# A change to a kernel

A Trainium2 kernel in raw Bass. Each change is traced through the code before it is run; then its result is given, and at the end why.

## The inputs

From the reference program:

~~~python
D_MODEL = 1024
BATCH = 1
SEQ = 512
DEPTH = 1
HEAD_DIM = 128
N_HEADS = D_MODEL // HEAD_DIM
GDN_HEADS = N_HEADS // 2
NSA_HEADS = N_HEADS - GDN_HEADS
GDN_WIDTH = GDN_HEADS * HEAD_DIM
NSA_WIDTH = NSA_HEADS * HEAD_DIM
GDN_CONV = 4
GDN_CHUNK = 64
CMP_BLOCK = 32
CMP_STRIDE = 16
SEL_BLOCK = 64
N_SELECT = 16
WINDOW = 512
Q_BLOCK = 128
D_FF = 2816
FFN_CONV = 3
N_GATES = 3
IN_SPLITS = (GDN_WIDTH, GDN_WIDTH, GDN_WIDTH, GDN_WIDTH, GDN_HEADS, GDN_HEADS,
             NSA_WIDTH, HEAD_DIM, HEAD_DIM, HEAD_DIM, HEAD_DIM, HEAD_DIM, HEAD_DIM,
             N_GATES * NSA_HEADS)
N_IN = 4 * GDN_WIDTH + 2 * GDN_HEADS + NSA_WIDTH + 6 * HEAD_DIM + N_GATES * NSA_HEADS
EPS = 1e-6
NEG_INF = -1e30
FORCE_BONUS = 1e4
CHUNK = 64
N_META = 16
META_PAD = (CHUNK - N_META % CHUNK) % CHUNK
RMS_EPS = 1e-6
GLA_HEADS = 4
GLA_DK = D_MODEL // 8
GLA_DV = D_MODEL // 4
GLA_GATE_RANK = 16
GLA_GATE_NORM = 16.0
GLA_QK = GLA_HEADS * GLA_DK
GLA_VW = GLA_HEADS * GLA_DV
def setup_inputs(seed=0):
    out = dict(first_inputs(seed))
    for name, value in second_inputs(seed + 1).items():
        if name != "x":
            out[name + "_2"] = value
    return out
def setup_inputs(seed=0):
    import zlib
    import numpy as np
    out = dict(_drawn_inputs(seed))
    spreads = {}
    factors = {'norm1_w': 4.274,
     'gdn_out_norm_w': 5.154,
     'nsa_q_norm_w': 8.0,
     'nsa_k_norm_cmp': 29.367,
     'nsa_k_norm_slc': 8.0,
     'nsa_k_norm_win': 8.0,
     'cmp_k_pos': 8.0,
     'cmp_v_pos': 61.259,
     'norm2_w': 3.692,
     'ffn_conv_b': 3.82,
     'gla_b_gate_2': 2.83,
     'gla_norm_w_2': 98.561,
     'ssd_d_2': 200.0,
     'ssd_norm_w_2': 182.304,
     'ln_final_w_2': 22.825,
     'ln_mix_w_2': 3.583,
     'ssd_conv_b_2': 32.753,
     'ln_ffn_w_2': 64.0}
    for name, (base, spread) in spreads.items():
        noise = np.random.default_rng([zlib.crc32(name.encode()), seed]).standard_normal(out[name].shape)
        drawn = base * np.exp(spread * noise) if base else spread * noise
        out[name] = __import__('jax').numpy.asarray(drawn.astype(out[name].dtype))
    for name, factor in factors.items():
        out[name] = (out[name] * factor).astype(out[name].dtype)
    return out
~~~

## The kernel

This version passes the check below. Parts that the changes do not touch are left out, as marked.

~~~python
import concourse.bass as bass
from concourse import mybir
from contextlib import ExitStack
F32 = mybir.dt.float32
R32 = mybir.dt.float32r
U32 = mybir.dt.uint32
ALU = mybir.AluOpType
ACT = mybir.ActivationFunctionType
AX = mybir.AxisListType
M, A_, S_ = ALU.mult, ALU.add, ALU.subtract
NEG = -1e30
EPS = 1e-6
class Mark:
    def __init__(self, name, sem, base):
        self.name, self.sem, self.base = name, sem, base
# ... lines 16 to 18 left out
    def wait_ge(self, mark, v):
        v += mark.base
        if v > self.met.get(mark.sem.name, 0):
            self.e.wait_ge(mark.sem, v)
            self.met[mark.sem.name] = v
    def then_inc(self, ins, mark):
        ins.then_inc(mark.sem, 1)
        self.sent[mark.name] = self.sent.get(mark.name, 0) + 1
        self.end = (mark, self.sent[mark.name])
    def settle(self):
        self.wait_ge(*self.end)
CHAINS = [
    [("ada_w", 2), ("w1", 24), ("at_s", 48), ("kV_mm", 3), ("ff", 68), ("qk_mm", 12), ("glo_mm", 2), ("vt_mm", 16),
     ("gk_t", 4), ("up_mm", 8), ("dt_mm", 1), ("x_mm", 48), ("gb_mm", 8), ("usk", 12), ("us", 8), ("w2", 8),
     ("wq_mm", 16), ("sco_mm", 16), ("u_t", 128), ("v_mm", 63), ("vd", 8)],
    [("ada", 22), ("G_mm", 5), ("vm_mm", 4), ("gkd_mm", 4), ("t_mm", 16), ("ijw_mm", 4)],
    [("cmp_h", 4), ("tm_mm", 5), ("g0_mm", 26), ("co_mm", 4), ("gS0_mm", 4), ("dt_c", 2), ("dt_e", 1), ("z_mm", 32),
     ("ab_mm", 112)],
    [("u_mm", 15), ("at_t", 48), ("go_mm", 4), ("gat_mm", 4), ("tM_mm", 4)],
    [("u_all", 15), ("g1_mm", 26), ("wS_mm", 3), ("ga_mm", 16), ("tB_mm", 4)],
    [("me_mm", 1), ("cmp2", 2), ("dc_mm", 2), ("g2_mm", 26), ("go_all", 4), ("gS_mm", 16), ("tBm_mm", 4)],
    [("at_pv", 16), ("go_mm2", 8), ("ss_mm", 32)],
    [("g3_mm", 26), ("gsq_mm", 4), ("cb_mm", 4)],
    [("gall", 4), ("sg_mm", 16)],
    [("scv", 1), ("st_sq", 40)],
    [("hi", 32), ("sco", 16), ("ge_u", 128)],
# ... lines 45 to 56 left out
    [("ada_sum", 22), ("go_rc", 4), ("r1", 8), ("fc", 44), ("qk_v", 8), ("glo", 2), ("G", 5), ("vm", 4), ("gk_m",
     4), ("om", 8), ("up", 8), ("raw0", 2), ("dt_v", 2), ("ctm", 8), ("gm", 8), ("r2", 8), ("pq", 16), ("seld", 8),
# ... lines 59 to 75 left out
class Sems:
    def __init__(self, nc, ctx):
        self.made = {}
        for row in CHAINS:
            sem, base = ctx.enter_context(nc.semaphore(row[0][0])), 0
# ... lines 81 to 99 left out
def together(*gens):
    for _ in weave(*gens):
# ... lines 102 to 121 left out
def flat(ap):
    return ap.rearrange("p a b -> p (a b)")
# ... lines 124 to 128 left out
def const_array():
# ... lines 130 to 154 left out
    return np.concatenate([a.astype(np.float32) for _, a in parts], axis=1)
# ... lines 156 to 162 left out
def build(nc, D, shapes):
    with ExitStack() as ctx:
        _build(nc, D, ctx)
def _plan():
    plan = []
    def want(name, lo, hi, n, parts=True):
        for i in range(lo, hi):
            plan.append((name, i, n, parts))
# ... lines 171 to 202 left out
    for g in range(4):
        want("xs2", 2 * g, 2 * g + 2, 2048)
        want("bc2", g, g + 1, 2048)
        want("z2", 2 * g, 2 * g + 2, 2048)
    want("gateb", 0, 4, 2048)
# ... lines 208 to 214 stand in the diff
def _build(nc, D, ctx):
    s = Sems(nc, ctx)
    def sb(name, shape, dt=F32, c=ctx):
        return c.enter_context(nc.sbuf_tensor(name, shape, dt))
    cst = sb("cst", [128, D["consts"].shape[1]])
    C = {k: cst[:, o:o + n] for k, (o, n) in CONST.items()}
    cols = sb("cols", [128, D["cols"].shape[1]])
    cc = {k: cols[:, o:o + n] for k, (o, n) in COLS.items()}
# ... lines 223 to 238 left out
    bank = [ctx.enter_context(nc.psum_tensor(f"bank{i}", [128, 512], F32)) for i in range(8)]
# ... lines 240 to 246 left out
    sd_ = nc.dram_tensor("score_spill", (4, 128, 2048), F32).ap()
    gd_ = nc.dram_tensor("gelu_spill", (64, 128, 2, ND), F32).ap()
    wd_ = nc.dram_tensor("weight_spill", (7, 64, 128, 2, 64), F32).ap()
    def norm_bufs(i, c):
        return ([sb(f"nt{j}_{i}", [128, 512], F32, c) for j in range(2)],
                [sb(f"nq{j}_{i}", [128, 512], F32, c) for j in range(3)],
# ... lines 253 to 302 left out
    with ExitStack() as ar:
        oT = sb("oT", [128, 8, 512], F32, ar)
        qk = sb("qk", [128, 8, 512], F32, ar)
        with ExitStack() as am:
# ... lines 307 to 311 left out
            msk = sb("msk", [128, 1024], U32, am)
# ... lines 313 to 326 left out
    lt, ltm = flat(oT[:, 0:4, :]), oT[:, 4, 0:64]
    g2w = oT[0:16, 5, :]
    glo = flat(oT[:, 6:8, :])[0:16, 0:528]
    ya = qk
    with ExitStack() as ar:
# ... lines 332 to 364 left out
        ysl = [sb(f"ysl{j}", [128, 2, 512], R32, ar) for j in range(3)]
        ya2 = sb("ya2", [128, 8, 512], F32, ar)
        mt = [sb(f"mt{j}", [128, 512], F32, ar) for j in range(3)]
        nb[3] = norm_bufs(3, ar)
        sb("up_to_raw", [128, 1532], F32, ar)
# ... lines 370 to 377 stand in the diff
        sr = sb("sr", [128, 256], F32, ar)
        top = sb("top", [128, 16, 16], F32, ar)
        tix = sb("tix", [128, 16, 16], U32, ar)
        best = sb("best", [128, 8, 16], F32, ar)
        pix = sb("pix", [128, 8, 16], U32, ar)
        pa = sb("pa", [128, 8, 16], U32, ar)
        paf = sb("paf", [128, 2, 128], F32, ar)
# ... lines 385 to 390 stand in the diff
        gst = [sb(f"gst{j}", [128, ND], F32, ar) for j in range(2)]
    cand = eq = s_[:, :, :].rearrange("p (h x) k -> p h (x k)", h=8)
    with ExitStack() as ar:
        gv = [sb(f"gv{j}", [128, 2, ND], F32, ar) for j in range(3)]
# ... lines 395 to 409 left out
    SLOT = {(n, i): k for k, (n, i, _, _) in enumerate(plan)}
# ... lines 411 to 416 left out
    def load(y, k):
# ... lines 418 to 423 left out
        y.e.dma_start(ring[k % 4][:, 0:n], D[name][i][:, 0:n]).then_inc(s(f"ring{k % 4}").sem, 16)
    def loads(y, name, lo, hi):
        for i in range(lo, hi):
            load(y, SLOT[name, i] + 4)
    def high(a, q):
# ... lines 429 to 433 left out
        a.then_inc(a.e.activation(wh[q % 2][:, 0:n], ring[k % 4][:, 0:n], ACT.Copy), s("whi"))
# ... lines 435 to 440 left out
    def next_high(a, name, i):
        if PART[SLOT[name, i]] + 2 < len(PART):
            high(a, PART[SLOT[name, i]] + 2)
# ... lines 444 to 446 left out
    def take(p, name, i):
        k = SLOT[name, i]
        if k in PART:
            p.wait_ge(s("parts"), PART[k] + 1)
            return wh[PART[k] % 2], wl[PART[k] % 2]
        p.wait_ge(s(f"ring{k % 4}"), 16 * (k // 4 + 1))
        return ring[k % 4]
    def gone(name, i, sem, v):
        k = SLOT[name, i]
        if k in PART:
            used[PART[k]] = (sem, v)
        else:
            freed[k] = (sem, v)
    def end_sc(a):
        a.then_inc(a.e.activation(dots[:, 0:1], C["ones"][:, 0:1], ACT.Copy), s("sc_end"))
    def end_ve(v):
        v.then_inc(v.e.memset(dots[:, 1:2], 0.0), s("ve_end"))
    def arrive(line, k):
        line.wait_ge(s("sc_end"), k)
        line.wait_ge(s("ve_end"), k)
    def mm(p, out, pairs, start=True, stop=True, check=True):
        for i, (l, r) in enumerate(pairs):
            ins = p.e.matmul(out, l, r, start=start and i == 0, stop=stop and i == len(pairs) - 1,
                             skip_group_check=not check)
        return ins
    def mm3(p, out, pairs, start=True, stop=True, check=True):
# ... lines 473 to 475 left out
        return mm(p, out, each, start, stop, check)
# ... lines 477 to 479 left out
    hk = lambda k: (hh[:, k, 16:528], hl[:, k, 16:528])
# ... lines 481 to 490 left out
    def dense(p, name, n0, n1, per, kt, rhs, ready, place, free, sem, v0, s0=0):
        for i in range(n0 // per, n1 // per):
            w = tiles(take(p, name, s0 + i), per, kt)
            if i == 0 and ready is not None:
                for a in range(per):
                    if free(a) is not None:
                        p.wait_ge(*free(a))
                for k in range(kt):
                    p.wait_ge(*ready(k))
                    for a in range(per):
                        ins = mm3(p, place(a), [(w(a, k), rhs(k))], k == 0, k == kt - 1)
                        if k == kt - 1:
                            p.then_inc(ins, sem)
                yield from range(per)
            else:
                for a in range(per):
                    n = i * per + a
                    if free(n) is not None:
                        p.wait_ge(*free(n))
                    p.then_inc(mm3(p, place(n), [(w(a, k), rhs(k)) for k in range(kt)]), sem)
                    yield n
            gone(name, s0 + i, sem, v0 + i * per + per)
    def run(g):
        for _ in g:
            pass
# ... lines 516 to 542 left out
    def norm_square(a, i, src, k, ready):
# ... lines 544 to 546 left out
        a.then_inc(a.e.activation(square_place(i, k)[:, :], src[:, k, :], ACT.Square), s("st_sq"))
# ... lines 548 to 568 left out
    def norm_roots(a, i, src):
        nt, nq, nr = nb[i]
        for k in range(8):
            if k >= 2:
                a.wait_ge(s("st_mm"), 8 * i + k - 1)
            a.then_inc(a.e.activation(nt[k % 2][:, :], src[:, k, :], ACT.Square), s("st_sq"))
# ... lines 575 to 592 left out
    def norm_ve(v, i, src, wcol, shift=None, out=None):
# ... lines 594 to 603 left out
        for k in range(8):
            if out is not None:
                v.then_inc(stt(v.e, out[:, k, :], src[:, k, :], wcol[:, k:k + 1], bank[6][:, :], M, M), s("fin"))
# ... lines 607 to 609 left out
            v.then_inc(stt(v.e, nq[k % 3][:, :], src[:, k, :], wcol[:, k:k + 1], bank[6][:, :], M, M), s("nq"))
# ... lines 611 to 614 left out
    h_ready = lambda i: lambda k: (s("h"), 8 * i + k + 1)
# ... lines 616 to 656 left out
    def first_sc(a):
        a.e.dma_start(cols[:, :], D["cols"]).then_inc(s("cols").sem, 16)
        a.e.dma_start(cst[:, :], D["consts"]).then_inc(s("consts").sem, 16)
        a.e.dma_start(mT[:, :, :], D["metaT"]).then_inc(s("meta").sem, 16)
        a.wait_ge(s("cols"), 16)
# ... lines 662 to 669 left out
    def first_ve(v):
        v.wait_ge(s("cols"), 16)
# ... lines 672 to 721 left out
    def units_square(a, x):
        for j in range(*UNITS[x]):
            src = unit[j][0]
            if j >= 4:
                a.wait_ge(s("u_mm"), j - 3)
            a.then_inc(a.e.activation(rs[j % 4][:, 0:src.shape[1]], src, ACT.Square), s("u_sq"))
# ... lines 728 to 731 left out
    def units_root(a, x):
        r, c, _ = units_at(x)
# ... lines 734 to 743 left out
    def units_scale(v, x):
        for j in range(*UNITS[x]):
            src, _, fac = unit[j]
            v.wait_ge(s("u_all"), j + 1)
            v.then_inc(stt(v.e, src, src, fac, bank[4 + j % 3][:, 0:src.shape[1]], M, M), s("u_fin"))
    cmp_in = lambda w: w[:, :].rearrange("p (a n) -> p a n", a=16)
    def compress_pe(p, c, half):
# ... lines 751 to 754 left out
        p.then_inc(mm(p, bank[3][:, 0:31], [(w[:, a, :], blk[:, 16 * half + a, :]) for a in range(16)],
                      half == 0, half == 1), s("cmp_h"))
        gone("cmpw1", 2 * c + half, s("cmp_h"), 2 * c + half + 1)
    def compressed_pe(p):
# ... lines 759 to 761 left out
        p.then_inc(mm(p, bank[3][:, 0:31], [(w2[:, 0:128], hidk[:, 0:31])], check=False), s("cmp2"))
        p.then_inc(mm(p, bank[3][0:31, 128:256], [(hid[:, 0:31], w2[:, 128:256])], check=False), s("cmp2"))
# ... lines 764 to 767 left out
    def blocks_ve(v, c):
        src = kvc[:, c, 0:512].rearrange("p (n s) -> p s n", s=16)
# ... lines 770 to 773 left out
        v.then_inc(v.e.tensor_tensor(blk[:, 0:16, :], src[:, :, 0:31], bc(pos[:, 0:16], 31), A_), s("ve"))
        v.then_inc(v.e.tensor_tensor(blk[:, 16:32, :], src[:, :, 1:32], bc(pos[:, 16:32], 31), A_), s("blk"))
# ... lines 776 to 779 left out
    def decay_pe(p):
# ... lines 781 to 783 left out
        p.then_inc(mm(p, bank[3][:, 0:16], [(C["upper"], g16)], check=False), s("dc_mm"))
        p.then_inc(mm(p, bank[3][:, 16:32], [(C["ones"], g16)], check=False), s("dc_mm"))
# ... lines 786 to 803 left out
    def decay_ve(v):
# ... lines 805 to 816 left out
        v.then_inc(v.e.tensor_copy(flat(sm["gc"][:, :, :]), bank[3][:, 0:16]), s("ve"))
        v.then_inc(v.e.tensor_copy(flat(sm["gt"][:, :, :]), bank[3][:, 16:32]), s("ve"))
# ... lines 819 to 833 left out
    def meta_high(a):
        a.wait_ge(s("me_v"), 2)
        a.then_inc(a.e.activation(hh[:, :, 0:16], q16[:, :, :], ACT.Copy), s("me_a"))
# ... lines 837 to 1014 left out
    READ = "AAADDDA"
# ... lines 1016 to 1043 left out
        for _ in range(j):
# ... lines 1045 to 1074 left out
    def lane_sc(a, j):
# ... lines 1076 to 1081 left out
        for _ in range(j):
            yield
        for i, what in enumerate(LANE):
# ... lines 1085 to 1100 left out
            elif what == "X0":
                a.then_inc(a.e.activation(t["X"], ps, ACT.Copy), sc)
            elif what == "w":
                a.then_inc(a.e.activation(t["wT"][:, :, :], ps, ACT.Copy), sc)
            else:
                a.then_inc(a.e.activation(t["u"][:, :, :], ps, ACT.Copy), sc)
# ... lines 1107 to 1111 left out
        for _ in range(j):
# ... lines 1113 to 1143 left out
    def chain_pe(p):
        lanes_read(p)
        for at in CHAIN:
# ... lines 1147 to 1166 left out
            elif what == "norm":
# ... lines 1168 to 1170 left out
                p.then_inc(column_sums(p, bank[3], flat(t["XT"][:, :, :]), True), s("go_mm"))
# ... lines 1172 to 1174 left out
    def chain_sc(a):
        for n in range(len(CHAIN)):
            yield
            for mt in range(4):
                t, at = chunk(mt), CHAIN_AT["norm", mt]
                if n == CHAIN_AT["out", mt]:
                    a.wait_ge(s("co_mm"), mt + 1)
                    a.then_inc(a.e.activation(t["out"], quad(bank[2][:, :]), ACT.Copy), s("c_o"))
# ... lines 1183 to 1187 left out
                if n == CHAIN_AT["all", mt] + 1:
                    a.wait_ge(s("go_m"), mt + 1)
                    a.then_inc(a.e.activation(hh[:, 0:4, 16 + 128 * mt:144 + 128 * mt], t["out"], ACT.Copy), s("go_hi"))
# ... lines 1191 to 1243 left out
    def attn_pe(p):
        for n in range(51):
# ... lines 1246 to 1270 left out
            if n >= 5 and n % 3 == 2:
# ... lines 1272 to 1282 left out
                p.then_inc(mm(p, pm[:, 128:256], pairs, check=False), s("at_pv"))
# ... lines 1284 to 1288 left out
    def attn_sc(a):
        for n in range(51):
# ... lines 1291 to 1308 left out
            if n >= 5 and n % 3 == 2:
# ... lines 1310 to 1312 left out
                a.then_inc(a.e.activation(hh[:, 4 + h, 16 + 128 * mt:144 + 128 * mt], pm[:, 128:256], ACT.Copy), s("at_hi"))
# ... lines 1314 to 1324 left out
                v.then_inc(v.e.tensor_reduce(s4[:, 0:1], ps[:, 0:span_of(n)], AX.X, ALU.max), s("ve"))
# ... lines 1326 to 1394 left out
    def ffn_sc(a):
# ... lines 1396 to 1408 left out
        for half in range(2):
            for n in range(22):
# ... lines 1411 to 1414 left out
                else:
# ... lines 1416 to 1418 left out
                    a.then_inc(a.e.activation(ffh[:, n // 2, :], fcv[t % 6][:, :], ACT.Copy), s("fhi"))
# ... lines 1420 to 1477 left out
    def gla_in_pe(p):
        p.wait_ge(s("me_h"), 1)
        for i in range(4):
            w = tiles(take(p, "qk2", i), 2, 8)
            for y in range(2):
                n = 2 * i + y
                if n == 0:
                    for k in range(8):
                        p.wait_ge(*h_ready(2)(k))
# ... lines 1487 to 1490 left out
                elif 2 <= n < 4:
                    p.then_inc(mm3(p, bank[n][:, :], [(w(y, k), hk(k)) for k in range(8)]), s("qk_mm"))
# ... lines 1493 to 1504 left out
        def decays():
            p.wait_ge(s("g2w"), 16)
            for h in range(4):
                p.wait_ge(*((s("glo"), 2) if h < 2 else (s("G"), h - 1)))
                p.then_inc(mm(p, bank[4 + h % 2][:, :], [(g2w[:, 128 * h:128 * h + 128], glo[:, 16:528])]), s("G_mm"))
            for h in range(4):
                ins = mm(p, bank[7][:, 256 + 16 * h:272 + 16 * h], [(g2w[:, 128 * h:128 * h + 128], glo[:, 0:16])],
                         check=False)
# ... lines 1513 to 1531 left out
    def gla_in_sc(a):
        arrive(a, 4)
        for n in range(4):
            a.wait_ge(s("qk_mm"), n + 1)
            a.then_inc(a.e.activation(qk[:, n, :], bank[n % 4][:, :], ACT.Copy, scale=128 ** -0.5), s("qk_a"))
# ... lines 1537 to 1542 left out
        for i in range(4):
            for j in range(4):
                a.wait_ge(s("vt_mm"), 4 * i + j + 1)
                a.then_inc(a.e.activation(vt[:, j, 256 * i:256 * i + 256], bank[j][:, 0:256], ACT.Copy), s("vt"))
# ... lines 1547 to 1555 left out
    def gla_in_ve(v):
# ... lines 1557 to 1563 left out
                v.then_inc(v.e.tensor_copy(km[:, n - 4, :], ps[:, 0:16]), s("ve"))
# ... lines 1565 to 1569 left out
        for x in range(2):
            v.wait_ge(s("glo_mm"), x + 1)
            v.wait_ge(s("xsp"), 16)
# ... lines 1573 to 1593 left out
    def logs_sc(a):
        a.wait_ge(s("xsp"), 16)
# ... lines 1596 to 1650 left out
        v.then_inc(v.e.tensor_copy(glg[h % 2][:, :].unsqueeze(2), by8(eG)[:, :, 63:64]), s("ve"))
# ... lines 1652 to 1663 left out
    def gscan_pe(p):
# ... lines 1665 to 1683 left out
        for h in range(5):
# ... lines 1685 to 1695 left out
            if here:
# ... lines 1697 to 1703 left out
                p.then_inc(mm(p, bank[1][:, 0:256], [(kdmt[:, :], vm[:, 256 * h:256 * h + 256])]), s("gS0_mm"))
# ... lines 1705 to 1745 left out
    def gscan_sc(a):
        def copied(b, dv):
            a.wait_ge(s("go_mm2"), 2 * b + dv + 1)
            a.then_inc(a.e.activation(oT[:, 2 * b + dv, :], bank[4 + dv][:, :], ACT.Copy), s("go_c"))
# ... lines 1750 to 1778 left out
        for k in range(8):
            a.wait_ge(s("om"), k + 1)
            a.then_inc(a.e.activation(oh[:, k, :], oT[:, k, :], ACT.Copy), s("oh"))
# ... lines 1782 to 1857 left out
    def gates_pe(p):
        for t in range(16):
# ... lines 1860 to 1868 left out
            p.then_inc(mm3(p, bank[6 + x][:, :], [(w(x, k), hk(k)) for k in range(4, 8)], start=False), s("ga_mm"))
# ... lines 1870 to 1935 left out
    def project_pe(p, T):
# ... lines 1937 to 1944 left out
        if T == 6:
            p.wait_ge(s("up"), 8)
            p.wait_ge(s("dt_av"), 1)
            p.then_inc(mm(p, bank[3][:, 0:160], [(C["cum64"], flat(av[:, :, :]))], check=False), s("dt_c"))
            p.then_inc(mm(p, bank[3][:, 160:320], [(C["same64"], flat(av[:, :, :]))], start=False, check=False), s("dt_c"))
            p.then_inc(mm(p, bank[5][:, 0:256], [(C["ones"], al2)]), s("dt_e"))
# ... lines 1951 to 2011 left out
    def project_sc(a, T):
        g, i = (T - 1) // 20, (T - 1) % 20
        if 0 <= T - 1 < 80:
            ps = bank[(T - 1) % 2]
            if i < 12:
# ... lines 2017 to 2022 left out
                a.then_inc(a.e.activation(raw[n % 2][:, 3 + 264 * x:267 + 264 * x], ps[:, 0:264], ACT.Copy), s("pj_x"))
# ... lines 2024 to 2049 left out
    def decays_sc(a, T):
# ... lines 2051 to 2065 left out
        if T == 9:
            a.wait_ge(s("dt_e"), 1)
            a.then_inc(a.e.activation(flat(eal[:, :, :]), bank[5][:, 0:256], ACT.Exp), s("dt_x"))
    def project_turn_sc(a, g, i):
        xsg, Bt, ps = sets[g % 2]["xsg"], sets[g % 2]["Bt"], bank[2]
        if i in (6, 8, 10, 12):
# ... lines 2072 to 2075 left out
            a.then_inc(a.e.activation(xsg[:, :, 128 * n:128 * n + 128], quad(ps[:, :]), ACT.Copy), s("pj_t"))
        elif i == 14:
# ... lines 2078 to 2082 left out
            a.then_inc(a.e.activation(xsm, ps[0:16, :], ACT.Copy), s("pj_tM"))
        elif i == 16:
            a.wait_ge(s("tB_mm"), g + 1)
            a.then_inc(a.e.activation(Bt[:, :, :], quad(ps[:, :]), ACT.Copy), s("pj_tB"))
        elif i == 18:
# ... lines 2088 to 2090 left out
            a.then_inc(a.e.activation(Bm[:, :], ps[0:16, 0:128], ACT.Copy), s("pj_tBm"))
# ... lines 2092 to 2121 left out
    def decays_ve(v, T):
# ... lines 2123 to 2143 left out
        if T == 7:
            v.wait_ge(s("dt_c"), 2)
            v.then_inc(v.e.tensor_copy(flat(ac[:, :, :]), bank[3][:, 0:160]), s("ve"))
            v.settle()
            v.then_inc(ts(v.e, nac[:, :, :], ac[:, 0:4, :], -1.0, M), s("ve"))
            v.then_inc(tt(dtx, bank[3][:, 160:320], flat(ac[:, :, :]), S_), s("dt_v"))
# ... lines 2150 to 2156 left out
            v.then_inc(v.e.tensor_copy(te[:, 8, :], x[:, 4, :]), s("ve"))
# ... lines 2158 to 2220 left out
    def scan_sc(a, t, o):
# ... lines 2222 to 2239 left out
        elif j == 3 and fin_at(g, o):
            for n in fin_at(g, o):
# ... lines 2242 to 2246 left out
                a.then_inc(a.e.activation(fin_place(g, n)[:, 0, :], fin_bank(g, n)[:, :], ACT.Copy,
# ... lines 2248 to 2332 left out
    def ssd_sc(a):
        for T in range(TICKS):
# ... lines 2335 to 2337 left out
            if T - 1 in LAST:
                next_high(a, *LAST[T - 1])
        end_sc(a)
# ... lines 2341 to 2361 left out
    def out2_pe(p):
        for k in range(12):
            h_, l_ = take(p, "upssd", k // 2)
# ... lines 2365 to 2373 left out
            gone("upssd", k // 2, s("usk"), k + 1)
        for n in range(8):
            w = tiles(take(p, "upssd", 6 + n // 4), 4, 4)
            p.then_inc(mm3(p, ob[n][:, :], [(w(n % 4, k), ys_part(p, 12 + k)) for k in range(4)], start=False), s("us"))
            gone("upssd", 6 + n // 4, s("us"), n + 1)
        w = tiles(take(p, "wout2", 0), 2, 8)
        for k0, k1 in ((0, 7), (7, 8)):
            for n in range(2):
                for k in range(k0, k1):
                    p.wait_ge(s("ml"), k + 1)
                    ins = mm3(p, ob[n][:, :], [(w(n, k), hk(k))], k == 0, k == 7)
                if k1 == 8:
                    p.then_inc(ins, s("w2"))
        gone("wout2", 0, s("w2"), 2)
        run(dense(p, "wout2", 2, 8, 2, 8, hk, None, lambda n: ob[n][:, :], lambda n: None, s("w2"), 0))
        norm_pe(p, 3)
    def out2_sc(a):
        for i in range(6):
            next_high(a, "upssd", i)
        for n in range(8):
            a.wait_ge(s("gm"), n + 1)
            a.then_inc(a.e.activation(hh[:, n, 16:528], mt[n % 3][:, :], ACT.Copy), s("mh"))
            if n in (4, 7):
                next_high(a, "upssd", 6 if n == 4 else 7)
        arrive(a, 7)
        r2 = lambda k: (s("r2"), k + 1)
        for i in range(3):
            next_high(a, "wout2", i)
# ... lines 2402 to 2406 left out
        next_high(a, "wout2", 3)
        norm_root(a, 3)
        norm_high(a, 3)
        end_sc(a)
    def out2_ve(v):
# ... lines 2412 to 2417 left out
        arrive(v, 7)
        v.wait_ge(s("ya2"), 16)
        for n in range(8):
# ... lines 2421 to 2424 left out
            v.then_inc(tt(m, m, ya2[:, n, :], A_), s("gm"))
# ... lines 2426 to 2435 left out
            norm_add(v, 3, n - 1)
            if n in (1, 3, 5):
                next_low(v, "wout2", n // 2)
        norm_mean(v, 3)
# ... lines 2440 to 2472 stand in the diff
            v.wait_ge(s("wq_mm"), n + 1)
# ... lines 2474 to 2509 stand in the diff
                          rep(top[:, 2 * h + 1, :], 16), A_), s("ve"))
        v.settle()
# ... lines 2512 to 2518 stand in the diff
            v.then_inc(ts(v.e, pa[:, :, :], pix[:, :, :], by, op), s("ve"))
            v.settle()
            v.then_inc(v.e.tensor_copy(paf[:, x, :], flat(pa[:, :, :])), s("ve"))
        yield
        for c in range(2):
# ... lines 2524 to 2530 left out
            for h in range(8):
                e3 = eq[:, h, :].rearrange("p (k a) -> p k a", k=16)
                v.then_inc(tt(e3, e3, rep(top[:, 2 * h + c, :], 16), M), s("ve"))
# ... lines 2534 to 2541 left out
        v.then_inc(tt(w3, best[:, :, :], best[:, :, 0:1].to_broadcast([128, 8, 16]), S_), s("wdf"))
        v.wait_ge(s("wex"), j + 1)
        v.then_inc(v.e.tensor_reduce(red8[:, 0, :], w3, AX.X, A_), s("ve"))
# ... lines 2545 to 2547 left out
        v.then_inc(tt(w3, w3, bc(red8[:, 1, :], 16), M), s("wsel"))
        if j == 0:
            v.then_inc(stt(v.e, gsel[0:GT, 0, :], sel[0:GT, 0, :], 128.0, sel[0:GT, 1, :], M, A_), s("gsel"))
            v.wait_ge(s("wsel"), 1)
# ... lines 2552 to 2565 stand in the diff
    def hot_pe(p, j):
        yield
        yield
        p.wait_ge(s("wsel"), j + 1)
        if j:
            p.wait_ge(s("ijw"), j)
        for c in range(3):
            ins = tr(p, bank[4][:, 128 * c:128 * c + 128], sel[:, c, :])
        p.then_inc(ins, s("ijw_mm"))
        yield
        yield
        yield
        for t, q in quads(j):
            if t >= 3:
                p.wait_ge(s("stg"), t - 2)
            p.wait_ge(s("ab"), t + 1)
            for z in range(4):
                ins = mm(p, bank[5 + t % 3][:, 128 * z:128 * z + 128], [(Ah[t % 3][:, z, :], Bh[t % 3][:, z, :])],
                         start=z == 0, check=False)
            p.then_inc(ins, s("ab_mm"))
            yield
        yield
# ... lines 2588 to 2593 stand in the diff
                a.wait_ge(s(f"wst{b % 2}"), 64 * (b // 2))
            a.wait_ge(s("ab_mm"), t + 1)
            a.then_inc(a.e.activation(place[:, :, 4 * (q % 16):4 * (q % 16) + 4].rearrange("p j t -> p t j"),
                                      quad(bank[5 + t % 3][:, :]), ACT.Copy), s("stg"))
            yield
        yield
    def hot_ve(v, j):
        for _ in range(3):
# ... lines 2602 to 2605 left out
        v.then_inc(v.e.tensor_copy(flat(ijw[:, :, :]), bank[4][:, 0:384]), s("ijw"))
# ... lines 2607 to 2617 left out
        for _ in range(3):
            yield
    def hot_sy(y, j):
        for _ in range(5):
# ... lines 2622 to 2631 left out
        yield
    def choose(top, hot, start):
        yield from top(0)
        for j in range(3):
            yield from weave((hot(j), 1), (top(j + 1), 0.75))
# ... lines 2637 to 2643 stand in the diff
        yield from choose(lambda j: top_ve(v, j), lambda j: hot_ve(v, j), start_ve(v))
    def choose_sy(y):
        yield from choose(lambda j: top_sy(y, j), lambda j: hot_sy(y, j), start_sy(y))
    def u_pe(p):
        for t in range(128):
            if t % 2 == 0:
                w = tiles(take(p, "u", t // 2), 2, 8)
# ... lines 2651 to 2654 left out
            p.then_inc(mm3(p, bank[t % 4][:, 0:ND], [(w(t % 2, k), hkd(k)) for k in range(4, 8)], start=False), s("u_t"))
            if t % 2:
                gone("u", t // 2, s("u_t"), t + 1)
            yield
    def u_sc(a):
        for t in range(128):
            yield
            if t % 2:
                next_high(a, "u", t // 2)
            a.wait_ge(s("u_t"), t + 1)
# ... lines 2665 to 2675 left out
    def u_sy(y):
        for t in range(128):
            if t % 2 == 0:
                loads(y, "u", t // 2, t // 2 + 1)
            yield
# ... lines 2681 to 2693 stand in the diff
        together((u_ve(v), 1), (choose_ve(v), CHOOSE))
    vbank = [bank[(4 + d) % 8] for d in range(8)]
    def fetch(y, i):
        if i < 3:
            y.wait_ge(s("ab_mm"), 112)
# ... lines 2699 to 2714 left out
    def upper(a, i):
        a.wait_ge(s("gw"), i + 1)
        if i >= 2:
            a.wait_ge(s("v_mm"), i - 1)
        a.then_inc(a.e.activation(ph[i % 2][:, :, :], gv[i % 3][:, :, :], ACT.Copy), s("ph"))
# ... lines 2720 to 2730 left out
    def turned_sc(a, x):
        a.wait_ge(s("hT_mm"), x + 1)
        a.then_inc(a.e.activation(hT[:, 512 * x:512 * x + 512], bank[4][:, :], ACT.Copy), s("hT"))
    def gather_po(g):
# ... lines 2735 to 2738 left out
        for n in range(128):
            if n >= 4:
                g.wait_ge(s("gd"), n - 3)
            g.e.indirect_dma_start(ub[n % 4][:, :], None, D["urow" if n < 64 else "vrow"],
# ... lines 2743 to 2771 left out
    def start_idle():
        for _ in range(6):
            yield
    def start_sy(y):
        for i in range(3):
            fetch(y, i)
        yield from start_idle()
    def start_pe(p):
        p.wait_ge(s("ijw"), 4)
        turned_pe(p, 0)
        yield
        yield
        yield
        p.wait_ge(s("hT"), 1)
        turned_pe(p, 1)
        yield
        yield
        yield
# ... lines 2790 to 2801 left out
    def start_ve(v):
        for _ in range(5):
# ... lines 2804 to 2808 left out
    def v_pe(p):
        p.wait_ge(s("stg"), 112)
        p.wait_ge(s("hT"), 2)
        for i in range(64):
            h_, l_ = take(p, "v", i)
            p.wait_ge(s("pl"), i + 1)
            for d in range(8):
# ... lines 2816 to 2821 left out
                if i == 62:
                    p.wait_ge(s("gd"), 128)
                    for x in range(2):
                        ins = mm(p, vbank[d][:, 0:GT], [(acc[:, 128 * d:128 * d + 128], ident[:, GT * x:GT * x + GT])],
                                 start=False, check=False)
                if i == 63:
                    p.then_inc(ins, s("vd"))
            if i < 63:
                p.then_inc(ins, s("v_mm"))
            gone("v", i, s("v_mm") if i < 63 else s("vd"), i + 1 if i < 63 else 8)
# ... lines 2832 to 2844 left out
    def v_ve(v):
# ... lines 2846 to 2854 left out
        for d in range(8):
            v.wait_ge(s("vd"), d + 1)
# ... lines 2857 to 2860 left out
    def v_sy(y):
        y.e.dma_start(x3[:, :, :], xd_).then_inc(s("x3").sem, 16)
        for i in range(64):
            if i < 60:
                loads(y, "v", i, i + 1)
            if i + 3 < 64:
                fetch(y, i + 3)
        for d in range(8):
            y.wait_ge(s("fin"), d + 1)
            y.e.dma_start(D["out"][:, d, :], fin[:, d, :]).then_inc(s("out").sem, 16)
# ... lines 2871 to 2883 left out
    def scalar(e):
# ... lines 2885 to 2892 left out
        score_sc(a)
# ... lines 2894 to 2907 left out
    def sync(e):
        y = Line(e)
        y.e.dma_start(x0[:, :, :], D["xT"]).then_inc(s("x0").sem, 16)
        for k in range(4):
            load(y, k)
        loads(y, "ada", 0, 8)
        for name, lo, hi in (("win1", 0, 2), ("cmpw1", 0, 1), ("win1", 2, 3), ("cmpw1", 1, 2), ("win1", 3, 5),
# ... lines 2915 to 2917 left out
            loads(y, name, lo, hi)
# ... lines 2919 to 2923 left out
        loads(y, "ada", 12, 24)
        loads(y, "wout1", 0, 2)
        arrive(y, 3)
        y.e.dma_start(x1[:, :, :], D["xT"]).then_inc(s("x1").sem, 16)
        loads(y, "wout1", 2, 4)
        for half in range(2):
            loads(y, "wup", 11 * half, 11 * half + 11)
            loads(y, "wdn", 8 * half, 8 * half + 8)
        loads(y, "qk2", 0, 2)
        y.wait_ge(s("rd"), 16)
        y.e.dma_start(xd_, x1[:, :, :]).then_inc(s("xsp").sem, 16)
        arrive(y, 4)
        y.e.dma_start(msk[:, :], D["masks"]).then_inc(s("msk").sem, 16)
        y.wait_ge(s("xsp"), 16)
        y.e.dma_start(g2w, D["gate2w"]).then_inc(s("g2w").sem, 16)
        loads(y, "qk2", 2, 4)
        loads(y, "glow", 0, 1)
        loads(y, "v2", 0, 4)
        for t in range(16):
            if t % 2 == 0:
                loads(y, ("gout2", "gatea")[t // 8], t % 8 // 2, t % 8 // 2 + 1)
# ... lines 2945 to 2955 left out
        loads(y, "upgla", 0, 4)
# ... lines 2957 to 2959 left out
        loads(y, "dt2", 0, 1)
        def group(g):
            loads(y, "xs2", 2 * g, 2 * g + 2)
            loads(y, "bc2", g, g + 1)
            loads(y, "z2", 2 * g, 2 * g + 2)
        for g in range(4):
            group(g)
        loads(y, "gateb", 0, 2)
# ... lines 2968 to 2975 left out
        loads(y, "gateb", 2, 4)
        arrive(y, 7)
# ... lines 2978 to 2981 left out
        for i in range(6):
            if i < 3:
                for k in (2 * i + 6, 2 * i + 7):
                    y.wait_ge(s("usk"), k - 5)
                    part(k)
            loads(y, "upssd", i, i + 1)
        y.wait_ge(s("us"), 8)
        y.e.dma_start(x2[:, :, :], xd_).then_inc(s("x2").sem, 16)
# ... lines 2990 to 3002 stand in the diff
        g = Line(e)
        gather_po(g)
    with nc.Block() as block:
        block.gpsimd(pool)
        block.tensor(tensor)
# ... lines 3008 to 3010 left out
def _layout(I):
# ... lines 3012 to 3059 left out
    o["wq"] = fm(g["peer_w_q_2"], 2)
    o["subk"] = np.ascontiguousarray(g["peer_sub_keys_2"].reshape(16, 128, 128).transpose(2, 0, 1)).reshape(1, 128, 2048)
# ... lines 3062 to 3090 left out
    o["cols"] = np.ascontiguousarray(np.concatenate([a for _, a in parts], axis=1))
# ... lines 3092 to 3095 left out
def kernel(**inputs):
    import numpy as _np
    import concourse.bacc as _bacc
    from concourse import mybir as _mybir
    from concourse.bass_utils import run_bass_kernel_spmd as _run
    arrays = _layout(inputs)
    nc = _bacc.Bacc("TRN2", target_bir_lowering=False, num_devices=1)
    D = {}
    for name, a in arrays.items():
        D[name] = nc.dram_tensor("in_" + name, a.shape, _mybir.dt.from_np(a.dtype), kind="ExternalInput").ap()
    D["out"] = nc.dram_tensor("out_0", (128, 8, 512), _mybir.dt.float32, kind="ExternalOutput").ap()
    build(nc, D, None)
# ... lines 3108 to 3110 left out
~~~

## The check

Each version is built for the chip and then run in the instruction-level simulator with its race detector on. The run must end, and the outputs must be finite and agree with the reference within bounds. A version can fail by a data race, a semaphore race, a deadlock, NaN or inf, wrong values, a read of memory that it has not written, or a refusal by the build. The simulator fills memory that was never written with NaN and refuses most reads of bytes that still belong to an earlier tile.

## Change 1, to the kernel above

~~~diff
--- before.py
+++ after.py
@@ -208,7 +208,6 @@
     want("upssd", 0, 8, 2048)
     want("wout2", 0, 4, 2048)
     want("wq", 0, 8, 2048)
-    want("subk", 0, 1, 2048, False)
     want("u", 0, 64, 2048)
     want("v", 0, 64, 2048)
     return plan
@@ -370,8 +369,9 @@
         ysl = [sb(f"ysl{j}", [128, 2, 512], R32, ar) for j in range(3, 6)] + ysl
     dtx, al2, xsm = xd[:, 0:160], flat(sg[:, :, :])[:, 0:256], flat(dg[:, :, :])[0:16, :]
     with ExitStack() as ar:
+        sb("choice_lists", [128, 8192], F32, ar)
         pqT = sb("pqT", [128, 16, 512], F32, ar)
-        ssg = [sb(f"ssg{j}", [128, 2048], F32, ar) for j in range(2)]
+        sall = {j: sb(f"sall{j}", [128, 16, 128], F32, ar) for j in (2, 3, 0, 1)}
     gsel = sb("gsel", [128, 2, 128], U32)
     with ExitStack() as ar:
         s_ = sb("s_", [128, 16, 128], F32, ar)
@@ -385,6 +385,8 @@
         sel = sb("sel", [128, 3, 128], F32, ar)
         ijw = sb("ijw", [128, 3, 128], F32, ar)
         red8 = sb("red8", [128, 2, 8], F32, ar)
+        tops = [top, cols[:, 0:256].rearrange("p (n k) -> p n k", n=16), top, top]
+        tixs = [tix, cst[:, 256:512].bitcast(U32).rearrange("p (n k) -> p n k", n=16), tix, tix]
         Ah = [sb(f"Ah{j}", [128, 4, 128], F32, ar) for j in range(3)]
         Bh = [sb(f"Bh{j}", [128, 4, 128], F32, ar) for j in range(3)]
         stage = [sb(f"stage{j}", [128, 128, 64], F32, ar) for j in range(2)]
@@ -2440,33 +2442,54 @@
         next_low(v, "wout2", 3)
         norm_ve(v, 3, x2, cc["lnffn"])
         end_ve(v)
+    def score_part(p, n):
+        if n == 0:
+            p.wait_ge(s("subk"), 16)
+        p.wait_ge(s("pq"), n + 1)
+        if n >= 4:
+            p.wait_ge(s("sco"), n - 3)
+        for j in range(4):
+            ins = mm(p, bank[4 + n % 4][:, 128 * j:128 * j + 128], [(pqT[:, n, 128 * j:128 * j + 128], s_[:, n, :])],
+                     start=j == 0, check=False)
+        p.then_inc(ins, s("sco_mm"))
     def score_pe(p):
-        run(dense(p, "wq", 0, 16, 2, 8, hk, h_ready(3), lambda n: bank[n % 4][:, :],
-                  lambda n: (s("pq"), n - 3) if n >= 4 else None, s("wq_mm"), 0))
-        sk = take(p, "subk", 0)[:, 0:2048].rearrange("p (a n) -> p a n", a=16)
-        p.wait_ge(s("pq"), 16)
+        for n in dense(p, "wq", 0, 16, 2, 8, hk, h_ready(3), lambda n: bank[n % 4][:, :],
+                       lambda n: (s("pq"), n - 3) if n >= 4 else None, s("wq_mm"), 0):
+            if n >= 2:
+                score_part(p, n - 2)
+        score_part(p, 14)
+        score_part(p, 15)
+    def score_sc(a):
+        arrive(a, 8)
+        for n in range(16):
+            if n >= 2 and n % 2 == 0:
+                next_high(a, "wq", n // 2 - 1)
+            if n >= 2:
+                scores_sc(a, n - 2)
+        next_high(a, "wq", 7)
+        scores_sc(a, 14)
+        scores_sc(a, 15)
+        a.wait_ge(s("xsp"), 32)
+        end_sc(a)
+    def scores_sc(a, n):
+        a.wait_ge(s("sco_mm"), n + 1)
         for j in range(4):
-            for q in range(4):
-                if j:
-                    p.wait_ge(s("sco"), 4 * j + q - 3)
-                for x in range(4):
-                    n = 4 * q + x
-                    ins = mm(p, bank[4 + q][:, 128 * x:128 * x + 128], [(pqT[:, n, 128 * j:128 * j + 128], sk[:, n, :])],
-                             start=x == 0, check=False)
-                p.then_inc(ins, s("sco_mm"))
-        gone("subk", 0, s("sco_mm"), 16)
-    def score_sc(a):
-        for i in range(8):
-            next_high(a, "wq", i)
-        arrive(a, 8)
-        a.wait_ge(s("xsp"), 32)
-        for j in range(4):
-            for q in range(4):
-                a.wait_ge(s("sco_mm"), 4 * j + q + 1)
-                if j >= 2:
-                    a.wait_ge(s(f"ssp{j % 2}"), 16)
-                a.then_inc(a.e.activation(ssg[j % 2][:, 512 * q:512 * q + 512], bank[4 + q][:, :], ACT.Copy), s("sco"))
-        end_sc(a)
+            ins = a.e.activation(sall[j][:, n, :], bank[4 + n % 4][:, 128 * j:128 * j + 128], ACT.Copy)
+        a.then_inc(ins, s("sco"))
+    def top16(v, vals, idx, src, scratch):
+        v.settle()
+        v.then_inc(v.e.max(vals[:, 0:8], src), s("ve"))
+        v.settle()
+        v.then_inc(v.e.max_index(idx[:, 0:8], vals[:, 0:8], src), s("ve"))
+        v.then_inc(v.e.match_replace(scratch, vals[:, 0:8], src, -3e38), s("ve"))
+        v.settle()
+        v.then_inc(v.e.max(vals[:, 8:16], scratch), s("ve"))
+        v.settle()
+        v.then_inc(v.e.max_index(idx[:, 8:16], vals[:, 8:16], scratch), s("ve"))
+    def early_ve(v, n):
+        v.wait_ge(s("sco"), n + 1)
+        for j in range(2):
+            top16(v, tops[j][:, n, :], tixs[j][:, n, :], sall[j][:, n, :], sr[:, 0:128])
     def score_ve(v):
         arrive(v, 8)
         for n in range(16):
@@ -2474,36 +2497,33 @@
             v.then_inc(v.e.tensor_copy(pqT[:, n, :], bank[n % 4][:, :]), s("pq"))
             if n % 2:
                 next_low(v, "wq", n // 2)
+            if n >= 3:
+                early_ve(v, n - 3)
+        for n in range(13, 16):
+            early_ve(v, n)
         end_ve(v)
-    def top_idle():
-        for _ in range(3 + 8 + 1 + 8 + 1 + 6 + 1):
+    EARLY = 2
+    def top_idle(j):
+        for _ in range((11 if j >= EARLY else 0) + 1 + 8 + 1 + 6 + 1):
             yield
     def top_sc(a, j):
         w3 = sel[:, 2, :].rearrange("p (h k) -> p h k", h=8)
-        for _ in range(3 + 8 + 1 + 8 + 1 + 6):
+        for _ in range((11 if j >= EARLY else 0) + 1 + 8 + 1 + 6):
             yield
         a.wait_ge(s("wdf"), j + 1)
         a.then_inc(a.e.activation(w3, w3, ACT.Exp), s("wex"))
         yield
     def top_ve(v, j):
         tt = v.e.tensor_tensor
-        def top16(vals, idx, src, scratch):
-            v.settle()
-            v.then_inc(v.e.max(vals[:, 0:8], src), s("ve"))
-            v.settle()
-            v.then_inc(v.e.max_index(idx[:, 0:8], vals[:, 0:8], src), s("ve"))
-            v.then_inc(v.e.match_replace(scratch, vals[:, 0:8], src, -3e38), s("ve"))
-            v.settle()
-            v.then_inc(v.e.max(vals[:, 8:16], scratch), s("ve"))
-            v.settle()
-            v.then_inc(v.e.max_index(idx[:, 8:16], vals[:, 8:16], scratch), s("ve"))
-        for _ in range(3):
-            yield
-        v.wait_ge(s("sload"), 16 * (j + 1))
-        for n in range(16):
-            top16(top[:, n, :], tix[:, n, :], s_[:, n, :], sr[:, 0:128])
-            if n % 2:
+        top, tix = tops[j], tixs[j]
+        if j >= EARLY:
+            for _ in range(3):
                 yield
+            v.wait_ge(s("sload"), 16 * (j - EARLY + 1))
+            for n in range(16):
+                top16(v, top[:, n, :], tix[:, n, :], s_[:, n, :], sr[:, 0:128])
+                if n % 2:
+                    yield
         v.settle()
         for h in range(8):
             v.then_inc(tt(cand[:, h, :].rearrange("p (a b) -> p a b", a=16), bc(top[:, 2 * h, :], 16),
@@ -2512,7 +2532,7 @@
         v.then_inc(v.e.tensor_copy(top[:, :, :], tix[:, :, :]), s("ve"))
         yield
         for h in range(8):
-            top16(best[:, h, :], pix[:, h, :], cand[:, h, :], sr[:, :])
+            top16(v, best[:, h, :], pix[:, h, :], cand[:, h, :], sr[:, :])
             yield
         for x, (op, by) in enumerate(((ALU.logical_shift_right, 4), (ALU.bitwise_and, 15))):
             v.settle()
@@ -2552,14 +2572,11 @@
             v.then_inc(v.e.tensor_copy(gsel[0:GT, 1, :].bitcast(F32), sel[0:GT, 2, :]), s("gsel"))
         yield
     def top_sy(y, j):
-        if j:
+        if j >= EARLY:
             y.wait_ge(s("seld"), 2 * j)
-        else:
-            arrive(y, 9)
-            y.wait_ge(s("ssp0"), 32)
-            y.wait_ge(s("ssp1"), 32)
-        y.e.dma_start(s_[:, :, :], sd_[j].rearrange("p (a b) -> p a b", a=16)).then_inc(s("sload").sem, 16)
-        yield from top_idle()
+            y.wait_ge(s(f"ssp{j % 2}"), 16)
+            y.e.dma_start(s_[:, :, :], sd_[j].rearrange("p (a b) -> p a b", a=16)).then_inc(s("sload").sem, 16)
+        yield from top_idle(j)
     def quads(j):
         return [(32 * j + q - 16, q) for q in range(16 if j == 0 else 0, 32)]
     WST = 256, 192
@@ -2588,6 +2605,9 @@
     def hot_sc(a, j):
         for _ in range(5):
             yield
+        if j == 0:
+            a.wait_ge(s("ssp0"), 16)
+            a.wait_ge(s("ssp1"), 16)
         for t, q in quads(j):
             b, place = t // 16, stage[t // 16 % 2]
             if b >= 2:
@@ -2637,7 +2657,7 @@
         yield from hot(3)
         yield from start
     def choose_pe(p):
-        yield from choose(lambda j: top_idle(), lambda j: hot_pe(p, j), start_pe(p))
+        yield from choose(top_idle, lambda j: hot_pe(p, j), start_pe(p))
     def choose_sc(a):
         yield from choose(lambda j: top_sc(a, j), lambda j: hot_sc(a, j), start_sc(a))
     def choose_ve(v):
@@ -2681,13 +2701,11 @@
             y.wait_ge(s("ge_u"), t + 1)
             y.e.dma_start(gd_[t // 2][:, t % 2, :], gst[t % 2][:, :]).then_inc(s(f"gst{t % 2}").sem, 16)
             yield
-    CHOOSE = 1.05
+    CHOOSE = 0.96
     def experts_pe(p):
         together((u_pe(p), 1), (choose_pe(p), CHOOSE))
     def experts_sc(a):
         arrive(a, 9)
-        a.wait_ge(s("ssp0"), 32)
-        a.wait_ge(s("ssp1"), 32)
         together((u_sc(a), 1), (choose_sc(a), CHOOSE))
     def experts_ve(v):
         arrive(v, 9)
@@ -2990,13 +3008,14 @@
         loads(y, "upssd", 6, 8)
         loads(y, "wout2", 0, 4)
         loads(y, "wq", 0, 1)
+        y.wait_ge(s("gm"), 8)
+        y.e.dma_start(s_[:, :, :], D["subk"][0].rearrange("p (a n) -> p a n", a=16)).then_inc(s("subk").sem, 16)
         y.wait_ge(s("r2"), 8)
         y.e.dma_start(xd_, x2[:, :, :]).then_inc(s("xsp").sem, 16)
         loads(y, "wq", 1, 8)
-        for j in range(4):
-            y.wait_ge(s("sco"), 4 * j + 4)
-            y.e.dma_start(sd_[j], ssg[j % 2][:, :]).then_inc(s(f"ssp{j % 2}").sem, 16)
-        loads(y, "subk", 0, 1)
+        y.wait_ge(s("sco"), 16)
+        for j in (2, 3):
+            y.e.dma_start(sd_[j], flat(sall[j][:, :, :])).then_inc(s(f"ssp{j % 2}").sem, 16)
         together((u_sy(y), 1), (choose_sy(y), CHOOSE))
         v_sy(y)
     def pool(e):
~~~

### Trace

1. The hunks in order.
- Plan: `subk` leaves the ring, so every `u` and `v` slot moves down by one.
- Buffers: a 32 KiB pad `choice_lists`, `pqT`, and four 8 KiB `sall` tiles in the order 2, 3, 0, 1 replace `pqT` and `ssg`.
- `tops`/`tixs`: the lists of j=1 go into `cols[:, 0:256]` and `cst[:, 256:512]`.
- Score phase: `score_part` on banks 4 to 7, `scores_sc`, and `early_ve` for j=0 and 1.
- `top_*`: j<2 skips the load and the first lists, 11 yields fewer.
- `hot_sc`: j=0 waits for `ssp0` and `ssp1` at 16. `CHOOSE` becomes 0.96 and the 32-waits go from `experts_sc`.
- Sync: `subk` goes by DMA into `s_` after `gm` 8, and only `sall` 2 and 3 are spilled after `sco` 16.

2. Addresses, counted in bytes from the shared base. The pad is 0 to 32768, `pqT` to 65536, `sall2` to 73728, `sall3` to 81920, `sall0` to 90112, `sall1` to 98304. In the next stack `gsel` takes 0 to 1024 and `s_` runs to 9216, `sr` 10240, `top` 11264, `tix` 12288, `best` 12800, `pix` 13312, `pa` 13824, `paf` 14848, `sel` 16384, `ijw` 17920, `red8` 17984, `Ah` 24128, `Bh` 30272, `stage0` 63040, `stage1` 95808, then `gst`. What the score phase uses early (`s_`, `sr`, `top`, `tix`) lies inside the pad, apart from `pqT` and `sall`. The new stack ends at 98304, within the extent that `stage` and `gst` already need, so space does not grow.

3. Is `subk` in `s_` before it is read, and is `s_` free by then? `score_part` waits for `s("subk")` 16 at n=0. `cand` and `eq` overwrite `s_` only after `arrive(v, 9)`. That follows `sc_end` 9, after `sco` 16, hence after all 16 `sco_mm`. The later load at j=2 waits for `seld` 4, after the last `eq` product of j=1. Earlier owners come from a sibling stack, which also holds `ysl0`, `ya2`, `mt` and `nb[3]`. If `ysl0` opens that stack, 1024 to 9216 is `ysl` storage, last read by PE before `us` 8, which sync has already met. Lines 332 to 364 are left out, so the placement is not proven.

4. Does `pqT` at its new place hit something live? VE writes it after `arrive(v, 8)`, which covers the ACT and VE reads of `mt` and `nb[3]`. PE reads of those are followed by ACT and VE waits. The remaining reader is the DMA `xd_, x2`. Formerly `a.wait_ge(s("xsp"), 32)` stood before the `ssg` writes; now it stands after all score copies. If `x2` overlapped 32768 to 98304, `pqT` or `sall` would race with that spill. The definition of `x2` is left out. Old `ssg` lay at 32768 to 49152, where `mt` and `nb[3]`, live together with `x2`, would stand on the layout of step 3; the old wait could then have served only the expert buffers. This stays open, leaning harmless. The stage writers still sit behind it, through `end_sc`.

5. PE, ACT and VE loop by hand.
- n=0, 1: dense fills banks 0 and 1 and VE copies to `pq` 1 and 2. At VE n=1 `next_low(wq, 0)` needs the high part made by ACT at n=2, which needs `wq_mm` 2. That is already sent.
- n=2: PE runs dense 2, then part 0 (`pq` 1), bank 4. ACT does the high part first, then copies part 0.
- n=6: dense takes wq tile 3, whose low part comes at VE n=3 and high part at ACT n=4. ACT n=4 needs scores 1, issued by PE after dense 3. Part 4 then waits for `sco` 1 before rewriting bank 4.
- n=15: dense, part 13, then parts 14 and 15 with `sco` 11 and 12. VE n=15 runs early 12, then 13 to 15.
No cycle appears. The generator is exhausted, so `gone` for tile 7 still executes. ACT calls `next_high` for tiles 0 to 6 at n=2 to 14, then 7: eight calls as before.

6. PSUM. Bank 6 held the norm 3 factor that VE reads. Part 2 writes it after dense n=0 waited for `h_ready(3)` on all k, which follow the `nq` products. Banks 4 to 7 are read by ACT alone, after `sco_mm`, and VE reads banks 0 to 3. `start=j == 0` clears the bank once and the three other quarters overwrite clear bits, which the Trainium skill's PSUM page allows for disjoint columns.

7. Only the fourth ACT copy of each part increments `sco`. The Trainium skill's architecture of ScalarE queues is strict FIFO, so the last one covers the first three. Totals stay 16 for `sco_mm` and `sco`, matching `CHAINS`.

8. Values. `pqT[:, n, 128j:...]` times `s_[:, n, :]` puts tokens on partitions and keys on columns. `sall[j][:, n, :]` equals the old `s_` layout after reload, and flattening for the spill gives the same 2048. `top16` settles before each dependent read, and `sr` is reused only after a settle.

9. Spill and reload. j=2 waits for `ssp0` 16, j=3 for `ssp1` 16, with `sload` 16 and 32. Each semaphore has one spill, so no increments mix. ACT writes `stage0` first at t=0 in hot 0, behind both waits; `stage1`, over `sall2`, `sall3` and `sall0`, comes at t=16. `gst` covers only the tail of `sall1`, whose VE reads end before `ve_end` 9. Gather buffers are used only after `wst1` reaches 192, the last spill of `stage1`.

10. Yields: for j<2 VE gives 1+8+1+6+1=17, and `top_idle(j)` and `top_sc` give 17; for j≥2 all give 28. The same weave ratio runs on every engine.

11. Ring: with `subk` gone, `loads` of wq 1 to 7 fetch wq5 to u3, then `u`, then `v` to i=59: each slot once. Sync's `gm` 8 wait is already implied by the wq0 parts wait before it, so it adds no cycle.

12. The lists of j=1 in `cols` and `cst`. `lnffn` is done before `arrive` 8. Still needed later are the final norm column, `ones`, `ident` and index constants. Their offsets stand in left-out lines, so whether 0:256 and 256:512 avoid them cannot be read. `.bitcast(U32)` keeps four bytes, so the operand is legal. `s("subk")` is not in the printed chains, but names such as `ssp0` are not printed there either.

13. Weighing: every printed order closes. The open places are `x2` against `pqT` (race) and the constants overwritten by j=1 (wrong values). The riskiest new access is VE's write of `pqT` at 32768 and up, closed against `mt` and `nb[3]` by `arrive(v, 8)`. A pass is forecast, with a race as the likeliest alternative.

Verdict before the run: it passes the check (chance of passing: 68 in 100).

### Result

The version failed with a data race.

~~~text
PsumBankConflict: PSUM bank conflict (core 0): DVE READ(bank3) and the earlier PE WRITE(bank3) both use PSUM bank 3, partitions 0-31, and nothing orders them: the earlier instruction is PE instruction #8688 and engine DVE is only synchronized with PE instructions through #8685.
Prior Instruction I-10315 :  PE Matmult out=[dt.float32@bank3_set:[[512, 128], [1, 512]]] in=[dt.float32r@hh_set+16:[[4224, 128], [1, 512]], dt.float32r@wl1_set+1024:[[2048, 128], [1, 128]]] start_tensor_calc=False stop_tensor_calc=False tile_size=(128, 128) tile_position=(0, 0) 
Current Instruction I-24363 : DVE TensorCopy wait:S[ada_w]>=276 out=[dt.float32@pqT_set+1536:[[8192, 128], [1, 512]]] in=[dt.float32@bank3_set:[[512, 128], [1, 512]]]  update:S[ada_sum]++1
~~~

## Trying a fix

DVE's fourth `pqT` copy waits for `ada_w` at 276 and reads bank 3 while PE instruction #8688 may still write it; DVE is ordered only through #8685. In the first `CHAINS` row the counts before `wq_mm` sum to 272, so 276 should mean `wq_mm` 4. But `sco_mm` shares that physical semaphore. After dense n=2, `score_part(p, 0)` now adds an increment: 272+3+1 is 276 before dense n=3 finishes. Serial bases require all 16 `wq_mm` before `sco_mm`; the interleaving in the new `score_pe` broke that. The `sco_mm` waits from 289 are equally wrong. A repair can count the two names on different semaphores. The row with `z_mm` and `ab_mm` suits: the scores fall between those PE phases, so no semaphore is added.

~~~diff
--- before.py
+++ after.py
@@ -31,8 +31,8 @@
     [("ada_w", 2), ("w1", 24), ("at_s", 48), ("kV_mm", 3), ("ff", 68), ("qk_mm", 12), ("glo_mm", 2), ("vt_mm", 16),
      ("gk_t", 4), ("up_mm", 8), ("dt_mm", 1), ("x_mm", 48), ("gb_mm", 8), ("usk", 12), ("us", 8), ("w2", 8),
-     ("wq_mm", 16), ("sco_mm", 16), ("u_t", 128), ("v_mm", 63), ("vd", 8)],
+     ("wq_mm", 16), ("u_t", 128), ("v_mm", 63), ("vd", 8)],
     [("ada", 22), ("G_mm", 5), ("vm_mm", 4), ("gkd_mm", 4), ("t_mm", 16), ("ijw_mm", 4)],
     [("cmp_h", 4), ("tm_mm", 5), ("g0_mm", 26), ("co_mm", 4), ("gS0_mm", 4), ("dt_c", 2), ("dt_e", 1), ("z_mm", 32),
-     ("ab_mm", 112)],
+     ("sco_mm", 16), ("ab_mm", 112)],
     [("u_mm", 15), ("at_t", 48), ("go_mm", 4), ("gat_mm", 4), ("tM_mm", 4)],
     [("u_all", 15), ("g1_mm", 26), ("wS_mm", 3), ("ga_mm", 16), ("tB_mm", 4)],
~~~

With `sco_mm` elsewhere, 276 again needs the fourth `wq_mm`, and bank 3 is complete before DVE reads it. In its new row `sco_mm` starts at 78 and `ab_mm` at 94; PE issues all `z_mm`, then all scores, then all `ab_mm`, and the total of 206 is modest. What remains is hidden placement: `x2` against `pqT`, the owner before `s_`, and the constants under the j=1 lists. These could still show a race or wrong values, but a pass is likelier. Chance of passing: 73 in 100.

The patched version passed the check.

The run confirms that giving `sco_mm` a count apart from `wq_mm` is enough for the check; the patched version was not run on a chip. The patch cures the fault and gives up no overlap. It does not show that this row was needed rather than another. That all `z_mm` come before the scores rests on left-out lines, with `z2` before `wq` in the plan as support.

## Why change 1 failed

The deciding rule comes from the code: `v += mark.base` assumes that every increment of an earlier name in a row comes before the first of a later one, while `then_inc` merely adds 1. Before the change, `run(dense(...))` finished all 16 tiles before any score. The Trainium skill's PSUM page makes TensorE-write against VectorE-read on one bank and quadrant a `PSUM_COLLISION` with wrong data.

The trace in hindsight. Step 7 stopped short: "Totals stay 16 for `sco_mm` and `sco`, matching `CHAINS`." The totals are right, but the step took each name for its own counter and did not check the order in which the names of a row are incremented. The printed row ends its `wq` part with `("wq_mm", 16), ("sco_mm", 16)`, whose order the new loop breaks.

In step 5, "No cycle appears" is false for the same reason: it counted the two names as separate values. With bases, ACT at n=2 waits for 289. PE stops at 282, after dense 5 and `score_part(p, 3)`: `take` needs the high part of wq tile 3, which ACT makes only at n=4. This hang was not run. "That is already sent" holds, because `wq_mm` 2 is reached before any score. Step 13's "every printed order closes" falls with step 5.

Step 9 leaves out an overlap with `sall1`: `stage1`, 63040 to 95808, also covers the front of `sall1` (90112 to 98304). ACT writes `stage1` after `arrive(a, 9)`, so `ve_end` 9 orders it after VE's reads of `sall1`.

The two places left open in step 13, `x2` against `pqT` and the lists in `cols` and `cst`, are unchanged in the patched version, and its run reported neither.

To carry over. When a change interleaves two producers that used to run one after the other, look up whether their marks share a semaphore through bases, and recount each wait as base plus value along the new issue order.
